# A change to a kernel

A Trainium2 kernel in raw Bass. Each change is traced through the code before it is run; then its result is given, and at the end why.

## The inputs

From the reference program:

~~~python
D_MODEL = 1024
BATCH = 1
SEQ = 256
DEPTH = 2
HEAD_DIM = 64
HEADS_PER_GROUP = 8
DILATION_GROUPS = ((128, 1), (512, 4), (2048, 16))
N_GROUPS = len(DILATION_GROUPS)
ATTN_WIDTH = N_GROUPS * HEADS_PER_GROUP * HEAD_DIM
ATTN_OUT_WIDTH = HEADS_PER_GROUP * HEAD_DIM
CONV_CH = D_MODEL
CONV_WIDTH = 31
D_FF = ((8 * D_MODEL // 3 + 255) // 256) * 256
IN_WIDTH = 3 * ATTN_WIDTH + 2 * CONV_CH + 2 * D_MODEL
ROPE_THETA = 10000.0
Q_BLOCK = 128
EPS = 1e-6
NEG = -1e30
MIX_WIDTH = D_MODEL
FOURIER_WIDTH = MIX_WIDTH // 2
N_HEADS = (MIX_WIDTH - FOURIER_WIDTH) // HEAD_DIM
N_KV_HEADS = 2
KV_GROUP = N_HEADS // N_KV_HEADS
WINDOW = 128
BLOCK = 128
D_FF_2 = 2816
CONV_WIDTH_2 = 3
Q_COLS = N_HEADS * HEAD_DIM
KV_COLS = N_KV_HEADS * HEAD_DIM
IN_COLS = FOURIER_WIDTH + Q_COLS + 2 * KV_COLS
_drawn_inputs = setup_inputs
def setup_inputs(seed=0):
    out = dict(first_inputs(seed))
    for name, value in second_inputs(seed + 1).items():
        if name != "x":
            out[name + "_2"] = value
    return out
def setup_inputs(seed=0):
    import zlib
    import numpy as np
    out = dict(_drawn_inputs(seed))
    spreads = {}
    factors = {'ffn1_norm': 3.976,
     'mix_norm': 4.738,
     'q_norm': 8.0,
     'k_norm': 8.0,
     'conv_ln_g': 3.813,
     'conv_ln_b': 3.227,
     'ffn2_norm': 4.735,
     'norm1_2': 3.7,
     'b_fourier_2': 3.787,
     'q_norm_2': 8.0,
     'k_norm_2': 8.0,
     'sink_2': 8.0,
     'g_fourier_out_2': 6.17,
     'g_attn_out_2': 5.374,
     'norm2_2': 5.554,
     'conv_b_2': 5.508}
    for name, (base, spread) in spreads.items():
        noise = np.random.default_rng([zlib.crc32(name.encode()), seed]).standard_normal(out[name].shape)
        drawn = base * np.exp(spread * noise) if base else spread * noise
        out[name] = __import__('jax').numpy.asarray(drawn.astype(out[name].dtype))
    for name, factor in factors.items():
        out[name] = (out[name] * factor).astype(out[name].dtype)
    return out
~~~

## The kernel

This version passes the check below. Parts that the changes do not touch are left out, as marked.

~~~python
import math
import numpy as np
import concourse.bass as bass
from concourse import mybir
F32 = mybir.dt.float32
F32R = mybir.dt.float32r
ALU = mybir.AluOpType
ACT = mybir.ActivationFunctionType
AX = mybir.AxisListType
P = 128
D = 1024
S = 256
KT = D // P
L = 2
# ... lines 15 to 29 left out
UPW = 2 * HALF + S
OUT_BANKS = (6, 0, 1, 2)
OUT_BANKS2 = (0, 1, 2, 7)
QK_CHUNKS = 6
ROWS = 2 * QK_CHUNKS
FFN_CHUNKS = JT + PAIRS
VA0 = FFN_CHUNKS
GLU0 = VA0 + 4
# ... lines 38 to 56 left out
def _columns(table, spec):
    at = 0
    for name, n in spec:
        table[name] = at
        at += n
    return at
NP1 = _columns(P1, [("ffn1", 8), ("mix", 8), ("ffn2", 8), ("final", 8), ("glu_b", 16), ("qk_b", 24),
                    ("gate_b", 16), ("qk_g", 6), ("conv_w", 8 * TAPS), ("conv_b", 8), ("ln_g", 8),
                    ("ln_b", 8), ("proj_b", 8)])
NP2 = _columns(P2, [("norm1", 8), ("q_g", 1), ("k_g", 1), ("sink", 8), ("four_b", 4), ("four_g", 4),
                    ("attn_g", 4), ("norm2", 8), ("conv", JT * 8)])
C = {}
NCONST = _columns(C, [("ident", P), ("ones", P), ("heads", P), ("rot", P), ("cos1", S), ("sin1", S),
                      ("cos2", S), ("sin2", S), ("eps", 1), ("eps2", 1),
                      ("sums", 2 * HD - 2), ("mask1", 4 * S), ("mask2", 2 * S)])
V_BANKS = ((0, 1), (2, 3), (0, 1))
PROJ_BANKS = (2, 0, 3, 7)
GATE_BANKS = (2, 7)
Y_BANK = 0
LN_BANK = 1
QK_ORDER = ((0, 0), (1, 0), (0, 2), (1, 2), (0, 4), (1, 4), (0, 1), (1, 1), (0, 3), (1, 3), (0, 5), (1, 5))
def qk_tile(i):
    of_k, c = QK_ORDER[i]
    return 2 * (QK_CHUNKS * of_k + c)
def qk_gain(i):
# ... lines 82 to 90 stand in the diff
SLOTS1 = CHUNKS1 - (FFN2_0 - RING0) // 2
def slot_of(c):
    if RING0 <= c < FFN2_0:
        return (RING0 + (c - RING0) // 2) % SLOTS
    return c % SLOTS
def second_half(c):
    return RING0 <= c < FFN2_0 and (c - RING0) % 2 == 1
def at_in_slot(c):
    return CW // 2 if second_half(c) else 0
def ahead_of(c):
    if RING0 <= c < FFN2_0:
        return min((c - RING0 + 1) // 2, SLOTS)
    return {FFN2_0: 2, FFN2_0 + 1: 1}.get(c, 0)
def half_chunk_1(c):
    return PROJ0 <= c < FFN2_0
def half_chunk_2(c):
    return c in (B_K, B_V, B_SEQ, B_WO0 + 3, B_WO0 + 4)
class Count:
    def __init__(self, start):
        self.n = dict(start)
        self.loops = []
        self.followed = set()
    def at(self, name, ahead=0):
        v = self.n.get(name, 0) + ahead
        for reg, per in self.loops:
            if per.get(name, 0):
                v = reg * per[name] + v
        return v
    def up(self, name, k=1):
        self.n[name] = self.n.get(name, 0) + k
# ... lines 121 to 124 left out
        before = dict(self.n), self.followed
# ... lines 126 to 128 left out
        before = dict(self.n), self.followed
# ... lines 130 to 134 left out
    def leave(self, before, times):
        _, per = self.loops.pop()
        before, outer = before
        wrong = {k: (self.n[k] - before.get(k, 0), per.get(k, 0)) for k in self.followed
                 if self.n[k] - before.get(k, 0) not in (0, per.get(k, 0))}
        assert not wrong, wrong
        self.followed = outer
        for k, v in per.items():
            self.n[k] = before.get(k, 0) + v * times
_FFN_LOOP = dict(hi=3, lo=3, pe=3, slot=3, load0=16, load1=16, load2=16, half=1, up=2, silu=2, prod=2,
                 hidhi=2, hid=2)
# ... lines 146 to 150 left out
def _ffns(n):
    return dict(half=n * (PAIRS - 1), up=n * JT, silu=n * JT, prod=n * JT, hidhi=n * JT, hid=n * JT,
                dpair=3 * n)
PER_LAYER1 = dict(
    _stream(CHUNKS1, SLOTS1), loadb0=48, loadb1=48, loadb2=48, **_ffns(2), minus=len(ADDED), added0=16 * ADDED_IN[0], added1=16 * ADDED_IN[1],
    added2=16 * ADDED_IN[2], x=12, sq=12, stat=3, std=3, h32=8, hhi=16, h=16, prm=1,
    bv=32, sig=8, u=8, z=12, qstat=12, qstd=2, qrecip=2, rhi=2, qrstd=2, qbc=12, zg=12, turn0=4 * 64, turn1=4 * 64, turn2=4 * 64, rope=12, qk=12, bg=1, v=3, gate=8,
# ... lines 158 to 160 left out
PER_LAYER2 = dict(
    _stream(CHUNKS2, CHUNKS2), **_ffns(1), x=8, sq=8, ssum=2, stat=2, std=2, hhi=8, h=8, prm=1,
# ... lines 163 to 165 left out
class Semaphores:
    NAMES = ("const", "prmld", "gains", "xld0", "xld1", "xld2", "xld3", "load0a", "hi0a", "lo0a", "bv", "mask1", "mask2",
             "spread2", "hi", "lo", "pe", "x", "sq", "stat", "std", "h32", "hhi", "h", "prm", "silu", "prod", "hidhi", "hid",
# ... lines 169 to 172 left out
             "yf", "fsum", "fstat", "fstd", "mf", "wo", "fgain", "seam", "psq", "plink", "psum", "pstat", "pstd", "warm", "const2", "prmld2", "lo_q0", "spreadr", "qrecip", "rhi", "minus", "added0", "added1", "added2")
def build(nc, d):
    sem = {n: nc.alloc_semaphore("s_" + n) for n in Semaphores.NAMES}
# ... lines 176 to 191 left out
    sq = sb("sq", [P, KT, S], F32)
# ... lines 193 to 199 left out
    prm_all = sb("prm_all", [P, L * (NP1 + NP2)], F32)
    prm = sb("prm", [P, max(NP1, NP2)], F32)
    qk_bg = sb("qk_bg", [P, 4 * QK_CHUNKS], F32)
    gate_hb = sb("gate_hb", [P, 16], F32)
    std = sb("std", [P, 2, S], F32)
    rstd = sb("rstd", [P, 2, S], F32)
    small = sb("small", [P, 96], F32)
# ... lines 207 to 228 left out
    r_hi = sb("r_hi", [P, S], F32R, at_u + (KT * UPW + KT * S) * 4 + 8192)
# ... lines 230 to 270 left out
    psum = nc.alloc_psum_tensor("bank", [P, 8, 512], F32)
    bank = [psum[:, i, :] for i in range(8)]
# ... lines 273 to 276 left out
    nmx, den, rden, fgain, nsink = (small[:, 16 * i:16 * i + 16] for i in range(5))
    seam_gain = small[:, 64 + HEADS:64 + HEADS + L * KT]
# ... lines 279 to 286 left out
    def sp_program(sp):
        cnt = Count({})
        def chunk(c, src, half):
            sp.wait_ge(sem["lo"], cnt.up("lo") - ahead_of(c))
            w = CW // 2 if half else CW
            s, at = slot_of(c), at_in_slot(c)
            sp.dma_start(raw[:, s, at:at + w], src[:, 0:w]).then_inc((load_b if second_half(c) else load)[s], 16)
        def turn_halves(i):
            sp.wait_ge(sem["zg"], cnt.up("zg"))
            if i >= 3:
                sp.wait_ge(sem["rope"], cnt.at("rope", i - 2))
            for r in range(0, P, HD // 2):
                f = r ^ (HD // 2)
                sp.dma_start(zt[r:r + HD // 2, i % 3, 1, :, :], zt[f:f + HD // 2, i % 3, 0, :, :])\
                    .then_inc(sem[f"turn{i % 3}"], 16)
        def ffn_stream(layer, stream, cb, chunks):
            with sp.Fori(0, PAIRS) as i:
# ... lines 304 to 307 left out
        def first_stream(stream):
            def x_piece(p):
                sp.dma_start(x[:, 2 * p:2 * p + 2, :], d["x"][:, 2 * p:2 * p + 2, :]).then_inc(sem[f"xld{p}"], 16)
            x_piece(0)
            sp.wait_ge(sem["lo"], cnt.up("lo"))
            sp.dma_start(raw[:, 0, 0:CW // 2], stream[0][:, 0:CW // 2]).then_inc(sem["load0a"], 16)
            x_piece(1)
            sp.dma_start(raw[:, 0, CW // 2:CW], stream[0][:, CW // 2:CW]).then_inc(load[0], 16)
# ... lines 316 to 318 left out
            sp.dma_start(prm_all[:, 0:NP1], d["prm"][:, 0:NP1]).then_inc(sem["prmld"], 16)
            sp.dma_start(const[:, 0:C["heads"]], d["const"][:, 0:C["heads"]]).then_inc(sem["const"], 16)
            sp.dma_start(const[:, C["eps"]:C["sums"]], d["const"][:, C["eps"]:C["sums"]]).then_inc(sem["const"], 16)
            chunk(2, stream[2], False)
            with sp.Fori(0, PAIRS - 1) as i:
# ... lines 324 to 327 left out
        for l in range(L):
# ... lines 329 to 333 left out
            sp.dma_start(bv[:, :], d["bv"][l]).then_inc(sem["bv"], 16)
            if l == 0:
                sp.dma_start(const[:, C["heads"]:C["eps"]], d["const"][:, C["heads"]:C["eps"]]).then_inc(sem["const2"], 16)
                sp.dma_start(const[:, C["sums"]:C["mask1"]], d["const"][:, C["sums"]:C["mask1"]]).then_inc(sem["const2"], 16)
                sp.dma_start(prm_all[:, NP1:], d["prm"][:, NP1:]).then_inc(sem["prmld2"], 16)
                sp.dma_start(mask_f[:, :, :].rearrange("p a b -> p (a b)"), d["const"][:, C["mask1"]:C["mask2"]])\
                    .then_inc(sem["mask1"], 16)
            sp.dma_start(spread[:, :], d["spread"]).then_inc(sem["bv"], 16)
            for c in range(VA0, FFN2_0):
                chunk(c, d["w1"][l * CHUNKS1 + c], half_chunk_1(c))
                i = c - QK0 - 5
                if 0 <= i < 2 * QK_CHUNKS:
# ... lines 346 to 348 left out
            with sp.Fori(0, PAIRS - 1) as i:
# ... lines 350 to 353 left out
            cnt.end(layer, dict(lo=CHUNKS1, zg=2 * QK_CHUNKS, rope=2 * QK_CHUNKS))
        for l in range(L):
            layer = cnt.begin()
            chunk(0, d["w2"][l * CHUNKS2], half_chunk_2(0))
            if l == 0:
                sp.dma_start(mask2[:, :, :].rearrange("p a b -> p (a b)"), d["const"][:, C["mask2"]:NCONST])\
                    .then_inc(sem["mask2"], 16)
                halves = d["spread"].rearrange("p (j c) -> p j c", j=2)
                sp.dma_start(spread2[:, :, :], halves[:, :, 0:3 * P]).then_inc(sem["spread2"], 16)
            for c in range(1, B_FFN0):
                chunk(c, d["w2"][l * CHUNKS2 + c], half_chunk_2(c))
            ffn_stream(l, d["w2"], B_FFN0, CHUNKS2)
            cnt.end(layer, dict(lo=CHUNKS2))
        for c in range(2):
            chunk(c, d["w2"][c], half_chunk_2(c))
    def pe_program(pe):
        cnt = Count(dict(lo=SLOTS))
        first = {}
        mm = nc.tensor.matmul
        def mm3(out, w_hi, w_lo, a_hi, a_lo, start=False):
            mm(out, w_hi, a_hi, start=start, stop=False, skip_group_check=True)
            mm(out, w_hi, a_lo, start=False, stop=False, skip_group_check=True)
            return mm(out, w_lo, a_hi, start=False, stop=True, skip_group_check=True)
        def take(name, k=1):
            pe.wait_ge(sem[name], cnt.up(name, k))
        def tile(part, c, i, n=P):
            at = at_in_slot(c) + i * P
            return part[:, slot_of(c), at:at + n]
        def gates_and_values(t):
            c, out = GATE0 + t, bank[GATE_BANKS[t % 2]]
            take("lo")
            late = late_spread_at(t)
            for k in range(KT):
# ... lines 387 to 396 stand in the diff
                               h_hi[:, k, :], h_lo[:, k, :], start=(k == 0 and j == 0))
            last.then_inc(sem["pe"], 1)
        def pairs(c, out, k0, nk, a_hi, a_lo, start, ready=None, stat_after=None, by_halves=False, added=False,
                  final_after=None):
            if by_halves:
                pe.wait_ge(sem["lo0a"], 1)
            else:
                take("lo")
            for k in range(nk):
                if by_halves and k == KT // 2:
                    take("lo")
                if added and k == KT // 2:
                    take(f"added{c % SLOTS}", 16)
                if k == stat_after:
                    summed_stat()
                if k == final_after:
                    final_stat(bank[7][:, S:2 * S], 1)
                if ready and k % 2 == 0:
                    take(ready)
                for j in range(2):
                    last = mm3(out[:, j * S:(j + 1) * S], tile(hi, c, 2 * k + j), tile(lo, c, 2 * k + j),
                               a_hi[:, k0 + k, :], a_lo[:, k0 + k, :], start=start and k == 0 and j == 0)
            last.then_inc(sem["pe"], 1)
        def final_stat(out, seam):
            pe.wait_ge(sem["psum"], seam)
            mm(out, ones, psq[:, 0, :], start=True, stop=False, skip_group_check=True)
            mm(out, ones, psq[:, 1, :], start=False, stop=True, skip_group_check=True).then_inc(sem["pstat"], 1)
        def summed_stat():
            take("ssum")
            pe.wait_ge(sem["const"], 32)
            mm(bank[7][:, 0:S], ones, xsq[:, 0, :], start=True, stop=False, skip_group_check=True)
            mm(bank[7][:, 0:S], ones, xsq[:, 1, :], start=False, stop=True, skip_group_check=True)\
                .then_inc(sem["stat"], 1)
        def down_tile(c, k, m, h_hi, h_lo, start=False):
            return mm3(bank[2 + m // 2][:, (m % 2) * S:(m % 2 + 1) * S], tile(hi, c, 8 * k + m),
                       tile(lo, c, 8 * k + m), h_hi[:, k, :], h_lo[:, k, :], start=start)
        def down(c, first=False, of_hi=hid_hi, of_lo=hid_lo):
            take("lo")
            for k in range(2):
                take("hid")
                for m in range(KT):
                    last = down_tile(c, k, m, of_hi, of_lo, start=first and k == 0 and m % 2 == 0)
# ... lines 439 to 447 stand in the diff
        def ffn(cb, per, early, by_halves=False, carried=False):
            def next_tile(c, at, final_after=None):
                take("up")
                pairs(c, bank[at], 0, KT, n_hi, n_lo, True, final_after=final_after)
            def two_tiles():
                c = cb + 5
                next_tile(c, 1)
                if early:
                    down(c + 1)
                next_tile(c + (2 if early else 1), 0)
                if not early:
                    down(c + 2)
            pairs(cb, bank[0], 0, KT, n_hi, n_lo, True, ready="h", by_halves=by_halves)
            pairs(cb + 1, bank[1], 0, KT, n_hi, n_lo, True, stat_after=4 if by_halves else 2 if early and not carried else 3)
            cnt.up("sq", 4)
            pairs(cb + 2, bank[6], 0, KT, n_hi, n_lo, True)
            if early:
                down(cb + 3, True)
            next_tile(cb + (4 if early else 3), 0, 4 if carried else None)
            if not early:
                down(cb + 4, True)
            cnt.up("up", 1)
            times = PAIRS - 3 if early else PAIRS - 4
            with pe.Fori(0, times) as i:
                before = cnt.enter(i, per)
# ... lines 473 to 488 left out
        def qk_tail1(i):
            if 1 <= i <= 2 * QK_CHUNKS:
                take("z")
                m = (i - 1) % QK_CHUNKS
                if i - 1 == QK_CHUNKS:
                    pe.wait_ge(sem["qstd"], cnt.at("qstd", 1))
                w = C["sums"] + HD - 2 - 2 * m
                for j in range(2):
                    last = mm(bank[7][j * HD:(j + 1) * HD, 0:S], const[:, w:w + HD], zgsq[:, j, :], start=(m == 0),
                              stop=(m == QK_CHUNKS - 1), skip_group_check=True)
                last.then_inc(sem["qstat"], 1)
            for c in spread_at(i):
# ... lines 501 to 504 left out
                for part in (r_hi, r_lo):
                    for j in range(2):
                        half = slice(j * HD, (j + 1) * HD)
                        at = j * ROWS * HD + c * P
                        last = mm(bank[3 + 2 * (c % 2) + j][:, 0:S], spread_r[half, at:at + P], part[half, :],
                                  start=part is r_hi, stop=part is r_lo, skip_group_check=True)
                last.then_inc(sem["qbc"], 1)
        def late_spread(c):
            if c == QK_CHUNKS:
                take("qrstd")
            pe.wait_ge(sem["qk"], first["qk"] + c)
            for j in range(2):
                at = j * ROWS * HD + (c - QK_CHUNKS) * P
                for part in (r_hi, r_lo):
                    last = mm(bank[LN_BANK][:, j * S:(j + 1) * S], spread_r[:, at:at + P], part[:, :],
                              start=part is r_hi, stop=part is r_lo, skip_group_check=True)
# ... lines 521 to 577 left out
        def layer1(l):
            first["qk"] = cnt.at("qk")
            ffn(0, PER_FFN1, True, by_halves=l == 0, carried=l > 0)
            cnt.up("sq", 4)
            for j in range(4):
                value_chunk(j, VA0 + j, n_hi, n_lo, "h" if j < 2 else None)
# ... lines 584 to 605 left out
            pe.wait_ge(sem["qk"], first["qk"] + QK_CHUNKS)
            score_pair(0)
            for t in range(8):
# ... lines 609 to 612 left out
                if t == 3:
                    pe.wait_ge(sem["qk"], first["qk"] + 2 * QK_CHUNKS)
                if t < 7:
                    score_pair(t + 1)
                if t == 6:
                    take("csum", 3)
                    two_sums(sq).then_inc(sem["mu"], 1)
# ... lines 620 to 692 left out
        def head_norms(i):
# ... lines 694 to 696 left out
            for j in range(1 if i == 0 else 2):
                last = mm(out[:, j * S:(j + 1) * S], spread2[:, j, i * P:(i + 1) * P], rstd[:, i // 2, :], start=True, stop=True)
# ... lines 699 to 741 left out
        def layer2(l):
# ... lines 743 to 811 left out
            cnt.up("sq", 4)
# ... lines 813 to 905 left out
        for l in range(L):
            before = cnt.begin()
            layer1(l)
            cnt.end(before, PER_LAYER1)
        for l in range(L):
            before = cnt.begin()
            layer2(l)
            cnt.end(before, PER_LAYER2)
    def act_program(act):
        cnt = Count(dict(pe=SLOTS))
        now = {"x": x, "wide": sq}
        fn = nc.scalar.activation
        def take(name, k=1):
            act.wait_ge(sem[name], cnt.up(name, k))
        def split(c, half=False, added=False):
            s, at = slot_of(c), at_in_slot(c)
            w = CW // 2 if half else CW
            if second_half(c):
                act.wait_ge(load_b[s], cnt.up(f"loadb{s}", 16))
            else:
                act.wait_ge(load[s], cnt.up(f"load{s}", 16))
            act.wait_ge(sem["pe"], cnt.up("slot") - ahead_of(c))
            fn(hi[:, s, at:at + w], raw[:, s, at:at + w], ACT.Copy).then_inc(sem["hi"], 1)
            if added:
                act.wait_ge(sem["hi"], cnt.at("hi", 1))
                fn(lo[:, s, CW // 2:CW], hi[:, s, CW // 2:CW].bitcast(F32), ACT.Copy, scale=-1.0).then_inc(sem["minus"], 1)
            cnt.up("hi")
        def load_sqrt():
            act.wait_ge(sem["const"], 32)
            fn(small[:, 90:91], eps, ACT.Sqrt)
        def final_gains():
            act.wait_ge(sem["prmld2"], 16)
            for l in range(L):
                gains = slice(l * NP1 + P1["final"], l * NP1 + P1["final"] + KT)
                fn(fgain[:, l * KT:(l + 1) * KT], prm_all[:, gains], ACT.Square).then_inc(sem["fgain"], 1)
            act.wait_ge(sem["fgain"], L)
            fn(fgain, fgain, ACT.Sqrt, bias=eps).then_inc(sem["fgain"], 1)
        def fused_inputs(l):
            if l == 0:
                act.wait_ge(sem["fgain"], L + 1)
                act.wait_ge(sem["seam"], L)
            def final_squares(p):
                for t in (2 * p, 2 * p + 1):
                    out, src = xsq[:, t, :], x[:, t, :]
                    if l == L - 1:
                        out, src = natural(out), evens_first(src)
                    last = fn(out, src, ACT.Square, scale=fgain[:, l * KT + t:l * KT + t + 1])
                last.then_inc(sem["sq"], 1)
            def gain(t):
                return seam_gain[:, l * KT + t:l * KT + t + 1]
            if l < L - 1:
# ... lines 957 to 980 left out
        def scaled_high(p):
            take("h32")
            fn(n_hi[:, 2 * p:2 * p + 2, :], now["wide"][:, 2 * p:2 * p + 2, :], ACT.Copy).then_inc(sem["hhi"], 1)
        def direct_high(p, src, gain, in_order=False):
            take("x")
            for t in (2 * p, 2 * p + 1):
# ... lines 987 to 989 left out
                last = fn(out, part, ACT.Copy, scale=gain(t))
            last.then_inc(sem["hhi"], 1)
        def direct_input(p, gain):
            direct_high(p, now["x"], gain)
            fn(xsq[:, 2 * p:2 * p + 2, :], now["x"][:, 2 * p:2 * p + 2, :], ACT.Square).then_inc(sem["sq"], 1)
        def squares(p):
            take("x")
            fn(xsq[:, 2 * p:2 * p + 2, :], now["x"][:, 2 * p:2 * p + 2, :], ACT.Square).then_inc(sem["sq"], 1)
# ... lines 998 to 1013 left out
        def hidden(u):
            take("prod")
            fn(hid_hi[:, u, :], prod_t[:, u, :], ACT.Copy).then_inc(sem["hidhi"], 1)
        def last_hidden(u):
            take("prod")
            fn(last_hi[:, u, :], prod_t[:, u, :], ACT.Copy).then_inc(sem["hidhi"], 1)
        def end_hidden(u):
            take("prod")
            fn(end_hi[:, u, :], prod_t[:, u, :], ACT.Copy).then_inc(sem["hidhi"], 1)
# ... lines 1023 to 1055 left out
            silu1(0)
            last_hidden(0)
            split(c + 3)
            split(c + 4)
            silu1(1)
            last_hidden(1)
            split(c + 5)
            cnt.up("half")
            cnt.up("pe", 4)
        def qk_step1(i):
            take("pe")
            if i < 2 * QK_CHUNKS:
                src = bank[(QK0 + i) % 3]
                if i >= 3:
                    take("rope")
                for j in range(2):
                    t = qk_tile(i) + j
                    last = fn(zt[:, i % 3, 0, j, :], src[:, j * S:(j + 1) * S], ACT.Identity, scale=col(P1, "qk_g", qk_gain(i)),
                              bias=qk_bg[:, t:t + 1])
                last.then_inc(sem["zg"], 1)
            if 1 <= i <= 2 * QK_CHUNKS:
                take("qstat")
            if i in (QK_CHUNKS, 2 * QK_CHUNKS):
                fn(std[:, 0, :], bank[7][:, 0:S], ACT.Sqrt, scale=1.0 / HD, bias=eps).then_inc(sem["qstd"], 1)
            if i < 2 * QK_CHUNKS:
# ... lines 1081 to 1086 stand in the diff
                i = 2 * u + e
                fn(p_sb[:, e, :], p_sb[:, e, :], ACT.Exp, scale=-1.0, bias=nmx[:, i:i + 1],
                   accum_out=den[:, i:i + 1]).then_inc(sem["p"], 1)
        def normed_pair(u):
            take("rd")
            for e in range(2):
                i = 2 * u + e
                fn(p_sb[:, e, :], p_sb[:, e, :], ACT.Copy, scale=rden[:, i:i + 1]).then_inc(sem["pn"], 1)
        def pt_copies_pair(u):
            for e in range(2):
                take("pt")
                fn(pt_sb[:, e, :, :], bank[5 + e][:, :].rearrange("p (b q) -> p b q", b=4), ACT.Copy)\
                    .then_inc(sem["ptc"], 1)
        def y_copy(hp):
            fn(y_t[:, hp, :], bank[Y_BANK][:, 0:S], ACT.Copy).then_inc(sem["yc"], 1)
        def y_high(b):
            take("yc", 2)
            fn(yt_hi[:, 2 * b:2 * b + 2, :], y_t[:, 2 * b:2 * b + 2, :], ACT.Copy).then_inc(sem["ythi"], 1)
        def first_high(half):
            cols = slice(half * CW // 2, (half + 1) * CW // 2)
            if half == 0:
                act.wait_ge(sem["load0a"], 16)
            else:
                act.wait_ge(load[0], 16)
            fn(hi[:, 0, cols], raw[:, 0, cols], ACT.Copy).then_inc(sem["hi0a" if half == 0 else "hi"], 1)
        def first_inputs():
# ... lines 1113 to 1120 left out
            direct_high(3, x, gain)
            act.wait_ge(load[1], 16)
            fn(hi[:, 1, :], raw[:, 1, :], ACT.Copy).then_inc(sem["hi"], 1)
            for p in range(4):
                fn(xsq[:, 2 * p:2 * p + 2, :], x[:, 2 * p:2 * p + 2, :], ACT.Square).then_inc(sem["sq"], 1)
            take("prm")
        def layer1(l):
            if l == 0:
                first_inputs()
            else:
                fused_inputs(l - 1)
            ffn1(0, l > 0)
            if l:
                take("prm")
            for p in range(4):
                scaled_input(p)
            split(VA0 + 2)
            take("pe")
            split(VA0 + 3)
            take("pe")
            load_sqrt()
            take("stat")
            fn(std[:, 0, :], bank[7][:, 0:S], ACT.Sqrt, scale=1.0 / D, bias=eps)
            fn(small[:, 92:94], bank[6][:, 0:2], ACT.Sqrt, scale=1.0 / D, bias=eps).then_inc(sem["std"], 1)
            if l == 0:
# ... lines 1146 to 1155 stand in the diff
                split(c + 2, added=c + 2 in ADDED)
                take("pe")
                if t >= 2:
                    act.wait_ge(sem["u"], cnt.at("u", t - 1))
                fn(sgm[:, t % 2, :], bank[c % 3][:, S:2 * S], ACT.Sigmoid, bias=col(P1, "glu_b", 8 + t))\
                    .then_inc(sem["sig"], 1)
            take("u", 8)
# ... lines 1163 to 1172 stand in the diff
            for t in range(8):
                exps_pair(t)
                normed_pair(t)
                split(GATE0 + t + 2, half_chunk_1(GATE0 + t + 2), GATE0 + t + 2 in ADDED)
                if t:
                    take("o")
                    if t % 2 == 0:
                        y_copy(t // 2 - 1)
                if t == 7:
                    for p in range(4):
                        take("cc", 2)
                        fn(cv[:, 2 * p:2 * p + 2, :], sq[:, 2 * p:2 * p + 2, :], ACT.Square).then_inc(sem["csq"], 1)
                    take("conv", 8)
                    y_high(0)
                    split(PROJ0 + 2, True)
                    pt_copies_pair(t)
                take("pe")
                for j in range(2):
                    last = fn(gate[:, 2 * t + j, :], bank[GATE_BANKS[t % 2]][:, j * S:(j + 1) * S], ACT.Tanh, scale=0.5,
                              bias=gate_hb[:, 2 * t + j:2 * t + j + 1])
                last.then_inc(sem["gate"], 1)
                if t < 7:
                    pt_copies_pair(t)
            take("o")
            y_copy(3)
# ... lines 1198 to 1200 left out
            def norm_silu(p):
                take("cn")
                for j in range(2):
                    t = 2 * p + j
                    last = fn(cv[:, t, :], sq[:, t, :], ACT.Silu, scale=col(P1, "ln_g", t), bias=col(P1, "ln_b", t))
                last.then_inc(sem["cs"], 1)
            def silu_high(p):
                take("cs")
                fn(s_hi[:, 2 * p:2 * p + 2, :], cv[:, 2 * p:2 * p + 2, :], ACT.Copy).then_inc(sem["cshi"], 1)
# ... lines 1210 to 1223 left out
            def mix_high(p):
                take("mix")
                fn(h_hi[:, 2 * p:2 * p + 2, :], sq[:, 2 * p:2 * p + 2, :], ACT.Copy).then_inc(sem["mixhi"], 1)
# ... lines 1227 to 1301 left out
        def high_part(out, full, name):
            return fn(out, full, ACT.Copy).then_inc(sem[name], 1)
        def head_inputs(i):
# ... lines 1305 to 1310 left out
            fn(zz[:, at:at + nt, :], src, ACT.Copy, scale=col(P2, "k_g" if i == 0 else "q_g")).then_inc(sem["z"], 1)
# ... lines 1312 to 1320 left out
        def pt_copy(h, qt):
# ... lines 1322 to 1324 left out
            fn(pt2[:, qt, :, :], bank[5][:, :].rearrange("p (b q) -> p b q", b=4), ACT.Copy).then_inc(sem["ptc"], 1)
        def y_out(h):
            act.wait_ge(sem["o"], cnt.at("o", 1))
            fn(ysq[:, h, :], bank[6][:, 0:S], ACT.Square).then_inc(sem["asq"], 1)
            fn(ya[:, h, :], bank[6][:, 0:S], ACT.Copy).then_inc(sem["yc"], 1)
        def dft_high(st, part):
            src = bank[st] if part == 0 else bank[(2, 7)[st]]
            fn(g_hi[:, st, part, :], src[:, :], ACT.Copy, scale=small[:, 94 + st:95 + st]).then_inc(sem["ghi"], 1)
# ... lines 1333 to 1338 left out
        def layer2(l):
            at_norm1 = L * NP1 + l * NP2 + P2["norm1"]
            if l == 0:
                fused_inputs(L - 1)
            else:
# ... lines 1344 to 1346 left out
                for p in range(4):
                    if p == 2:
                        head_inputs(0)
                    fn(xsq[:, 2 * p:2 * p + 2, :], now["x"][:, 2 * p:2 * p + 2, :], ACT.Square).then_inc(sem["sq"], 1)
# ... lines 1351 to 1354 left out
            fn(small[:, 92:94], bank[4][:, 0:2], ACT.Sqrt, scale=1.0 / D, bias=eps if l else eps2).then_inc(sem["std"], 1)
# ... lines 1356 to 1434 left out
        fn(small[:, 91:92], small[:, 88:89], ACT.Copy)
# ... lines 1436 to 1439 left out
        for l in range(L):
            before = cnt.begin()
            layer1(l)
            cnt.end(before, PER_LAYER1)
        now["x"] = sq
        for l in range(L):
            before = cnt.begin()
            now["wide"] = sq if l == 0 else x
            layer2(l)
            cnt.end(before, PER_LAYER2)
    def dve_program(v):
        cnt = Count(dict(pe=SLOTS))
        now = {"x": x, "wide": sq}
        start = {}
        roped = {}
        def take(name, k=1):
            v.wait_ge(sem[name], cnt.up(name, k))
# ... lines 1457 to 1461 left out
        def split(c, half=False):
            s, at = slot_of(c), at_in_slot(c)
            w = CW // 2 if half else CW
            take("hi")
            v.tensor_tensor(lo[:, s, at:at + w], raw[:, s, at:at + w], hi[:, s, at:at + w].bitcast(F32), ALU.subtract)\
                .then_inc(sem["lo"], 1)
# ... lines 1468 to 1476 left out
        def norm_low(p):
            take("hhi")
            low_part(h_lo[:, 2 * p:2 * p + 2, :], sq[:, 2 * p:2 * p + 2, :], h_hi[:, 2 * p:2 * p + 2, :], "h")
# ... lines 1480 to 1488 left out
        def final_scale(l, rstd_f, tiles):
            for t in tiles:
                at = l * NP1 + P1["final"] + t
                out, part, scale = x[:, t, :], x[:, t, :], rstd_f
                if l == L - 1:
                    out, part, scale = natural(sq[:, t, :]), evens_first(part), evens_first(scale)
# ... lines 1495 to 1515 left out
        def paired_squares():
            take("sq", 4)
            link(v.tensor_tensor(xsq[:, 0:4, :], xsq[:, 0:4, :], xsq[:, 4:8, :], ALU.add))
            v.tensor_tensor(xsq[:, 0:2, :], xsq[:, 0:2, :], xsq[:, 2:4, :], ALU.add).then_inc(sem["ssum"], 1)
        def summed_squares():
            take("sq", 4)
# ... lines 1522 to 1524 left out
        def scaled_rstd():
            take("std")
            link(v.reciprocal(rstd[:, 0, :], std[:, 0, :]))
        def up(at, c, out):
            v.wait_ge(sem["pe"], c)
            v.tensor_tensor(out, two(bank[at][:, :]), rstd[:, 0, :].unsqueeze(1).broadcast_to([P, 2, S]), ALU.mult)\
# ... lines 1531 to 1534 left out
        def hidden(u):
            take("hidhi")
            low_part(hid_lo[:, u, :], prod_t[:, u, :], hid_hi[:, u, :], "hid")
        def last_hidden(u):
            take("hidhi")
            low_part(last_lo[:, u, :], prod_t[:, u, :], last_hi[:, u, :], "hid")
        def end_hidden(u):
            take("hidhi")
            low_part(end_lo[:, u, :], prod_t[:, u, :], end_hi[:, u, :], "hid")
# ... lines 1544 to 1546 left out
        def fused_residual(c, factor, l, split_first):
            def low(p):
                direct_low(p, x, lambda t: seam_gain[:, l * KT + t:l * KT + t + 1], l == L - 1)
# ... lines 1550 to 1605 left out
        def ffn1(cb, l, gain=None, carried=False):
# ... lines 1607 to 1630 left out
            if carried:
                v.tensor_copy(prm[:, 0:NP1], prm_all[:, l * NP1:(l + 1) * NP1]).then_inc(sem["prm"], 1)
                final_rstd(rstd[:, 1, :], std[:, 1, :], 1)
                split(cb + 7)
                final_scale(l - 1, rstd[:, 1, :], range(0, KT // 2))
                two_tiles(cb + 7, 1, pe_after(cb + 5), 0, pe_after(cb + 7))
                final_scale(l - 1, rstd[:, 1, :], range(KT // 2, KT))
# ... lines 1638 to 1655 left out
            split(c + 4, not gain and l == L - 1)
# ... lines 1657 to 1660 left out
            else:
                fused_residual(c + 3, 0.5, l, l == L - 1)
            if gain or l < L - 1:
# ... lines 1664 to 1671 left out
        def qk_scale(c, late=False):
# ... lines 1673 to 1675 left out
            norm_of = two(bank[LN_BANK]) if late else psum[:, 3 + 2 * (c % 2):5 + 2 * (c % 2), 0:S]
# ... lines 1677 to 1686 left out
        def conv_taps(u_done):
            for q in range(4):
# ... lines 1689 to 1707 left out
                if q:
# ... lines 1709 to 1711 left out
                    v.tensor_tensor(sq[:, 0:2, :], cv[:, 0:2, :] if q == 1 else sq[:, 0:2, :], cv[:, 2 * q:2 * q + 2, :],
                                    ALU.add).then_inc(sem["csum"], 1)
                    cnt.up("csum")
        def add_values(g, c, scale=None):
            v.wait_ge(sem["pe"], pe_after(c))
            for st in range(2):
                out, psum_v = v_sb[:, st, g * 512:(g + 1) * 512], bank[V_BANKS[g][st]][:, :]
                if scale is None:
                    last = v.tensor_tensor(out, psum_v, bv[:, g * 512:(g + 1) * 512], ALU.add)
                else:
                    last = v.scalar_tensor_tensor(out, psum_v, scale[:, st:st + 1], bv[:, g * 512:(g + 1) * 512],
                                                  ALU.mult, ALU.add)
            last.then_inc(sem["v"], 1)
# ... lines 1725 to 1750 left out
        def layer1(l):
            start["pe"] = cnt.at("pe")
            if l == 0:
                cnt.up("prm")
            roped["rope"] = cnt.at("rope")
            ffn1(0, l, "mix", carried=l > 0)
            summed_squares()
            split(VA0 + 2)
            split(VA0 + 3)
            take("std")
            link(v.reciprocal(small[:, 94:96], small[:, 92:94]))
            link(v.reciprocal(rstd[:, 0, :], std[:, 0, :]))
            split(VA0 + 4)
            take("bv", 32)
            if l == 0:
                v.wait_ge(sem["const2"], 32)
                v.wait_ge(sem["prmld2"], 16)
                for m in range(L):
                    at = m * NP1 + P1["final"]
                    next_at = (m + 1) * NP1 + P1["ffn1"] if m < L - 1 else L * NP1 + P2["norm1"]
                    v.tensor_tensor(seam_gain[:, m * KT:(m + 1) * KT], prm_all[:, at:at + KT],
                                    prm_all[:, next_at:next_at + KT], ALU.mult).then_inc(sem["seam"], 1)
                v.wait_ge(sem["seam"], L)
            add_values(0, VA0 + 1, small[:, 94:96])
            for p in range(4):
                n32 = sq[:, 2 * p:2 * p + 2, :]
                v.tensor_tensor(n32, n32, rstd[:, 0, :].unsqueeze(1).broadcast_to([P, 2, S]), ALU.mult)\
                    .then_inc(sem["h32"], 1)
# ... lines 1779 to 1786 stand in the diff
            u_done = cnt.at("u")
            cnt.up("u", 8)
            conv = conv_taps(u_done)
            def some_taps(n):
                for _ in range(n):
                    next(conv, None)
            for t in range(8):
                c = GLU0 + t
                split(c + 2, c + 2 in ADDED)
                take("sig")
                v.scalar_tensor_tensor(natural(upad[:, t, HALF:HALF + S]), evens_first(bank[c % 3][:, 0:S]),
                                       col(P1, "glu_b", t), evens_first(sgm[:, t % 2, :]), ALU.add, ALU.mult)\
                    .then_inc(sem["u"], 1)
                if t == 1:
                    for g in range(2 * GROUPS):
                        b = P1["qk_b"] + 4 * g
                        v.tensor_scalar(qk_bg[:, 4 * g:4 * g + 4], prm[:, b:b + 4], col(P1, "qk_g", g), None, ALU.mult)
                    v.tensor_scalar(gate_hb[:, :], prm[:, P1["gate_b"]:P1["gate_b"] + 16], 0.5, None, ALU.mult)\
                        .then_inc(sem["bg"], 1)
                if t:
                    some_taps(TAPS_GLU)
            turns = const[:, C["cos1"]:C["cos1"] + 2 * S].rearrange("p (h s) -> p h s", h=2)
            turns = turns.unsqueeze(2).broadcast_to([P, 2, 2, S])
            def key_rstd(batch):
                take("qstd")
                v.reciprocal(rstd[:, batch, :], std[:, 0, :]).then_inc(sem["qrecip"], 1)
            def key_low(batch):
                take("rhi")
                v.tensor_tensor(r_lo[:, :], rstd[:, batch, :], r_hi[:, :].bitcast(F32), ALU.subtract).then_inc(sem["qrstd"], 1)
            for i in range(12):
# ... lines 1817 to 1819 left out
                if i == QK_CHUNKS + 2:
# ... lines 1821 to 1823 left out
                if i == QK_CHUNKS + 1:
# ... lines 1825 to 1839 left out
            for t in range(8):
# ... lines 1841 to 1845 left out
                if t == 0:
                    add_values(2, V0 + 1)
# ... lines 1848 to 1855 left out
            for t in range(KT):
                v.scalar_tensor_tensor(evens_first(sq[:, t, :]), natural(bank[LN_BANK][:, 0:S]), -1.0 / D,
# ... lines 1858 to 1874 left out
            link(v.reciprocal(rstd[:, 0, :], std[:, 0, :]))
            def normed(p):
                for j in range(2):
                    last = v.tensor_tensor(sq[:, 2 * p + j, :], sq[:, 2 * p + j, :], rstd[:, 0, :], ALU.mult)
# ... lines 1879 to 1895 left out
            def mix_low(p):
                take("mixhi")
                low_part(h_lo[:, 2 * p:2 * p + 2, :], sq[:, 2 * p:2 * p + 2, :], h_hi[:, 2 * p:2 * p + 2, :], "mixh")
            for p in range(4):
# ... lines 1900 to 1906 left out
                v.tensor_tensor(sq[:, 2 * p:2 * p + 2, :], t1[:, :, :], t2[:, :, :], ALU.add).then_inc(sem["mix"], 1)
# ... lines 1908 to 1924 left out
        def ffn2(cb):
# ... lines 1926 to 1958 left out
                split(cb + 8)
                product(0, c3)
                up(0, i * 3 + (after0 + 1), ub[:, 1, :, 1:S + 1])
                split(cb + 9)
                conv3(1, at(1))
                product(1, c3)
                hidden(0)
                cnt.leave(before, PAIRS - 4)
            c = cb + FFN_CHUNKS - 7
            up(1, pe_after(c), ub[:, 0, :, 1:S + 1])
            split(c + 2)
            hidden(1)
            conv3(0, lambda q: col(P2, "conv", 16 * (PAIRS - 2) + q))
            split(c + 3)
            product(0, c3)
            up(0, pe_after(c + 1), ub[:, 1, :, 1:S + 1])
            last_hidden(0)
            conv3(1, lambda q: col(P2, "conv", 16 * (PAIRS - 2) + 8 + q))
            split(c + 4)
            product(1, c3)
            up(1, pe_after(c + 2), ub[:, 0, :, 1:S + 1])
            last_hidden(1)
            conv3(0, lambda q: col(P2, "conv", 16 * (PAIRS - 1) + q))
            split(c + 5)
            product(0, c3)
# ... lines 1984 to 1992 stand in the diff
                direct_residual(c + 6, 1.0, lambda t: prm_all[:, at + t:at + t + 1])
            else:
                residual(c + 6, 1.0)
                cnt.up("x", 4)
                cnt.up("hhi", 4)
                split(c + 8, half_chunk_2(1))
        def rope2(i):
            take("rot")
            nt, at = (1, 0) if i == 0 else (2, 2 * i - 1)
            c2, s2 = (const[:, C[n]:C[n] + S].unsqueeze(1).broadcast_to([P, nt, S]) for n in ("cos2", "sin2"))
            v.tensor_tensor(r1[:, 0:nt, :], zz[:, at:at + nt, :], c2, ALU.mult)
            link(v.tensor_tensor(r2[:, 0:nt, :], two(bank[6])[:, 0:nt, :], s2, ALU.mult))
            v.tensor_tensor(head_tiles(i), r1[:, 0:nt, :], r2[:, 0:nt, :], ALU.add).then_inc(sem["rope"], 1)
        def head_tiles(i):
            return qk2[:, 4:5, :] if i == 0 else qk2[:, 2 * i - 2:2 * i, :]
        def head_var(i):
            take("qstat")
            v.scalar_tensor_tensor(std[:, i, :], bank[7][:, 0:S], 1.0 / HD, epsv[:, :], ALU.mult, ALU.add)\
                .then_inc(sem["qvar"], 1)
        def head_rstd(i):
            take("qstd")
            v.reciprocal(rstd[:, i, :], std[:, i, :]).then_inc(sem["qrstd"], 1)
        def head_scale(i):
            take("qbc")
            v.wait_ge(sem["rope"], roped["rope"] + i + 1)
# ... lines 2018 to 2036 left out
        def dft_low(st, part):
            take("ghi")
            src = bank[st] if part == 0 else bank[(2, 7)[st]]
            v.scalar_tensor_tensor(g_lo[:, st, part, :], src[:, :], small[:, 94 + st:95 + st],
# ... lines 2041 to 2043 left out
        def mix_half(i, src, gain, tiles):
            link(v.reciprocal(rstd[:, i, :], std[:, i, :]))
            for b in range(2):
                for t in (2 * b, 2 * b + 1):
                    last = v.scalar_tensor_tensor(src[:, t, :], src[:, t, :], col(P2, gain, t), rstd[:, i, :], ALU.mult, ALU.mult)
# ... lines 2049 to 2057 left out
        def layer2(l):
            start["pe"] = cnt.at("pe")
            roped["rope"] = cnt.at("rope")
            v.tensor_copy(prm[:, 0:NP2], prm_all[:, L * NP1 + l * NP2:L * NP1 + (l + 1) * NP2]).then_inc(sem["prm"], 1)
# ... lines 2062 to 2068 left out
            link(v.reciprocal(small[:, 94:96], small[:, 92:94]))
# ... lines 2070 to 2080 left out
            for st in range(2):
                last = v.tensor_scalar(v2[:, st, :], bank[0][:, st * P:(st + 1) * P], small[:, 94 + st:95 + st], None, ALU.mult)
            last.then_inc(sem["v"], 1)
            head_var(1)
            if l == 0:
                final_rstd(fin[:, 1, :], fin[:, 0, :], 2)
                final_scale(L - 1, fin[:, 1, :], range(2))
# ... lines 2088 to 2111 left out
            if l == 0:
                final_scale(L - 1, fin[:, 1, :], range(2, KT))
# ... lines 2114 to 2154 left out
            now["layer"] = l + 1
            ffn2(B_FFN0)
        v.sem_inc(sem["lo"], SLOTS)
        v.memset(small[:, 88:89], 0.0).then_inc(sem["warm"], 1)
        cnt.up("hi", 2)
        first_inputs()
        for l in range(L):
            before = cnt.begin()
            layer1(l)
            cnt.end(before, PER_LAYER1)
        now["x"], now["wide"], now["layer"] = sq, x, 0
        for l in range(L):
            before = cnt.begin()
            layer2(l)
            cnt.end(before, PER_LAYER2)
    def pool_program(pool):
        cnt = Count({})
        for l in range(L):
            layer = cnt.begin()
            for c in ADDED:
                pool.wait_ge(sem["minus"], cnt.up("minus"))
                pool.dma_start(lo[:, c % SLOTS, CW // 2:CW], d["w1"][l * CHUNKS1 + c][:, CW // 2:CW], accum_op=ALU.add)\
                    .then_inc(sem[f"added{c % SLOTS}"], 16)
            cnt.end(layer, dict(minus=len(ADDED)))
    with nc.Block() as block:
# ... lines 2180 to 2188 stand in the diff
        @block.scalar
        def _(act):
            act_program(act)
        @block.vector
        def _(v):
            dve_program(v)
        @block.gpsimd
        def _(pool):
            pool_program(pool)
def _tiles(w, rows, cols):
    return w.reshape(rows, P, cols, P).transpose(0, 2, 1, 3)
def _chunk(tiles):
    a = np.concatenate(tiles, axis=1)
    return np.pad(a, ((0, 0), (0, CW - a.shape[1])))
def _pair_chunks(w, tile_pairs, k0=0, nk=None):
    t = _tiles(w, w.shape[0] // P, w.shape[1] // P)
    nk = nk or t.shape[0]
    return [_chunk([t[k, j] for k in range(k0, k0 + nk) for j in pair]) for pair in tile_pairs]
def _ffn_chunks(up, down, early):
    ups = _pair_chunks(up, [(j, JT + j) for j in range(JT)])
    t = _tiles(down, JT, KT)
    downs = [_chunk([t[2 * i + k, m] for k in range(2) for m in range(KT)]) for i in range(PAIRS)]
    out = ups[0:2]
    for i in range(1, PAIRS):
        out += [ups[2 * i], downs[i - 1], ups[2 * i + 1]] if early and i < PAIRS - 1 else [ups[2 * i], ups[2 * i + 1], downs[i - 1]]
# ... lines 2214 to 2260 left out
def _layout(i):
    w1, bv, prm = [], [], []
    for l in range(L):
# ... lines 2264 to 2272 left out
        qk_chunks = [_pair_chunks(w, [(2 * t, 2 * t + 1) for t in range(QK_CHUNKS)]) for w in (q, k)]
# ... lines 2274 to 2295 left out
    for l in range(L):
# ... lines 2297 to 2335 left out
~~~

## The check

Each version is built for the chip and then run in the instruction-level simulator with its race detector on. The run must end, and the outputs must be finite and agree with the reference within bounds. A version can fail by a data race, a semaphore race, a deadlock, NaN or inf, wrong values, a read of memory that it has not written, or a refusal by the build. The simulator fills memory that was never written with NaN and refuses most reads of bytes that still belong to an earlier tile. The race detector takes semaphore waits and drains, with what follows from them, as order. Queue order serves between TensorE's matmuls and transposes, except in the row-tile case below; on another engine it does not order a compute instruction's write after an earlier compute instruction's read, whatever the distance. It also counts as data races, when nothing orders them, two engines on one PSUM bank and 32-partition quadrant, reads included; two matmuls from different row tiles of one tiling mode into one bank and quadrant; and two Pool instructions in which different Q7 cores both read or both write the same 16 partitions, the cores being counted from each operand's start partition. A wait on an engine's compute instruction covers its earlier compute instructions. Most reads of SBUF or PSUM bytes last written under another tensor's name are refused, padding included.

## Change 1, to the kernel above

~~~diff
--- before.py
+++ after.py
@@ -82,9 +82,9 @@
     of_k, c = QK_ORDER[i]
     return GROUPS * of_k + c // 2
 def spread_at(i):
-    return {8: [0], 9: [1], 10: [2], 11: [3], 12: [4, 5]}.get(i, [])
+    return {9: [0, 1], 10: [2, 3], 11: [4], 12: [5]}.get(i, [])
 def late_spread_at(t):
-    return {0: [6], 1: [7, 8], 2: [9, 10], 3: [11]}.get(t, [])
+    return {1: [6, 7], 2: [8, 9], 3: [10, 11]}.get(t, [])
 ADDED = tuple(range(GLU0 + 2, QK0 + 12)) + tuple(range(GATE0, GATE0 + 6))
 ADDED_IN = tuple(sum(c % SLOTS == s for c in ADDED) for s in range(SLOTS))
 RING0 = PROJ0 + 2
@@ -387,10 +387,10 @@
                 if k == KT // 2 and c in ADDED:
                     take(f"added{c % SLOTS}", 16)
                 if k == 2 and t:
+                    if t == 1:
+                        take("v")
                     value_pair(t - 1)
-                if late and (k == 7 or (k == 4 and t)):
-                    if t == 0:
-                        take("v")
+                if late and k in (4, 7):
                     late_spread(late.pop(0))
                 for j in range(2):
                     last = mm3(out[:, j * S:(j + 1) * S], tile(hi, c, 2 * k + j), tile(lo, c, 2 * k + j),
@@ -439,9 +439,10 @@
                 last.then_inc(sem["half" if k == 0 else "pe"], 1)
         def last_down(c, of_hi, of_lo):
             take("lo")
-            take("hid", 2)
             for m in range(KT):
                 for k in range(2):
+                    if m == 0:
+                        take("hid")
                     last = down_tile(c, k, m, of_hi, of_lo)
                 if m % 2:
                     last.then_inc(sem["dpair" if m < KT - 1 else "pe"], 1)
@@ -1081,6 +1082,9 @@
                 for j in range(2):
                     last = fn(zgsq[:, j, :], src[:, j * S:(j + 1) * S], ACT.Square, bias=col(P1, "qk_b", qk_tile(i) + j))
                 last.then_inc(sem["z"], 1)
+        def reciprocal_high(batch):
+            take("qrecip")
+            fn(r_hi[:, :], rstd[:, batch, :], ACT.Copy).then_inc(sem["rhi"], 1)
         def exps_pair(u):
             for e in range(2):
                 take("nm")
@@ -1146,10 +1150,10 @@
                 final_gains()
             split(VA0 + 4)
             take("pe")
+            split(VA0 + 5)
             for p in range(4):
                 take("h32")
                 fn(h_hi[:, 2 * p:2 * p + 2, :], sq[:, 2 * p:2 * p + 2, :], ACT.Copy).then_inc(sem["hhi"], 1)
-            split(VA0 + 5)
             take("pe")
             for t in range(8):
                 c = GLU0 + t
@@ -1163,10 +1167,11 @@
             take("bg")
             for i in range(2 * QK_CHUNKS + 2):
                 split(QK0 + i + 2, added=QK0 + i + 2 in ADDED)
+                if i == 2 * QK_CHUNKS + 1:
+                    reciprocal_high(1)
                 qk_step1(i)
-                if i in (QK_CHUNKS + 1, 2 * QK_CHUNKS + 1):
-                    take("qrecip")
-                    fn(r_hi[:, :], rstd[:, i // (2 * QK_CHUNKS), :], ACT.Copy).then_inc(sem["rhi"], 1)
+                if i == QK_CHUNKS + 1:
+                    reciprocal_high(0)
             take("rope", 3)
             take("qk", QK_CHUNKS)
             cnt.up("qk", QK_CHUNKS)
@@ -1779,8 +1784,8 @@
                 if p:
                     norm_low(p - 1)
             norm_low(3)
+            add_values(1, VA0 + 3, small[:, 94:96])
             split(VA0 + 5)
-            add_values(1, VA0 + 3, small[:, 94:96])
             v.tensor_copy(spread_r[:, :], spread[:, :]).then_inc(sem["spreadr"], 1)
             v.memset(upad[:, :, 0:HALF], 0.0)
             v.memset(upad[:, :, HALF + S:UPW], 0.0)
@@ -1984,9 +1989,9 @@
             up(0, pe_after(c + 3), ub[:, 1, :, 1:S + 1])
             end_hidden(0)
             conv3(1, lambda q: col(P2, "conv", 16 * (PAIRS - 1) + 8 + q))
+            split(c + 6)
             product(1, c3)
             end_hidden(1)
-            split(c + 6)
             split(c + 7, half_chunk_2(0))
             if now["layer"] < L:
                 at = L * NP1 + now["layer"] * NP2 + P2["norm1"]
@@ -2180,9 +2185,10 @@
         @block.sync
         def _(sp):
             sp_program(sp)
-            sp.wait_ge(sem["x"], 4 + L * (PER_LAYER1["x"] + PER_LAYER2["x"]))
-            sp.dma_start(d["out"], sq[:, :, :]).then_inc(sem["out"], 16)
-            sp.wait_ge(sem["out"], 16)
+            for p in range(4):
+                sp.wait_ge(sem["x"], 1 + p + L * (PER_LAYER1["x"] + PER_LAYER2["x"]))
+                sp.dma_start(d["out"][:, 2 * p:2 * p + 2, :], sq[:, 2 * p:2 * p + 2, :]).then_inc(sem["out"], 16)
+            sp.wait_ge(sem["out"], 64)
         @block.tensor
         def _(pe):
             pe_program(pe)
~~~

### Trace

1. The hunks in order.
 - `spread_at`: rows 0 to 5 move from tails 8–12 to `{9: [0, 1], 10: [2, 3], 11: [4], 12: [5]}`; banks 3–6, `r_hi`, `r_lo`, `qbc`.
 - `late_spread_at`: 6 to 11 move to t = 1, 2, 3, in bank `LN_BANK` = 1.
 - `gates_and_values`: `take("v")` moves from t = 0, k = 7 to t = 1, k = 2; late spreads run at k = 4 and 7.
 - `last_down`: one `take("hid", 2)` becomes two single takes.
 - ACT: new helper `reciprocal_high`; `split(VA0 + 5)` goes before the `h_hi` copies; `reciprocal_high(1)` goes before `qk_step1(13)`.
 - DVE: `add_values(1, ...)` goes before `split(VA0 + 5)`; in `ffn2`, `split(c + 6)` goes before `product(1, c3)`.
 - SP: the output leaves in four DMAs, with `out` waited at 64.

2. Does the early spread order overwrite a bank still being read? The banks are `bank[3 + 2 * (c % 2) + j]`: c = 0 uses 3 and 4, c = 1 uses 5 and 6, c = 2 uses 3 and 4 again. At tail 9 the two rows fall in different banks. At tail 10 rows 2 and 3 reuse both pairs, so rows 0 and 1 must have been scaled. The waits at the head of that loop (lines 501–504) are left out. The list order 0..5 is unchanged, so a wait by row number keeps its meaning. DVE row 0 needs only tail 9 on PE, and tail 9 needs nothing from row 0. The placement of `qk_scale` on DVE is left out; no cycle is shown.

3. Late spreads by hand. `late` is built afresh at each call, so `pop(0)` is safe. At t = 0 the list is empty. At t = 1 row 6 goes at k = 4 and row 7 at k = 7; t = 2 has 8 and 9; t = 3 has 10 and 11. All six are popped. Row 6 does `take("qrstd")` and waits `first["qk"] + 6`; row 11 waits +11, which row 10 meets after k = 4. The same two-in-one-t pattern existed at t = 2 with 9 and 10. The wait for `first["qk"] + 2 * QK_CHUNKS` stands at t = 3, as before, when row 11 was already in t = 3.

4. Does the moved `take("v")` leave bank 0 or 1 open? `V_BANKS[2]` is (0, 1), and DVE reads both in `add_values(2, V0 + 1)`, ending in `v`. PE first rewrites bank 0 through `value_pair(0)` (t = 1, k = 2) and bank 1 through row 6 (t = 1, k = 4). The new take comes directly before `value_pair(t - 1)` and so before both. Gates at t = 0 use bank 2. One take per layer remains, so the count stays whole.

5. `last_down`: at m = 0, k = 0 one `hid` is taken, then product part 0 is read; at k = 1 the second is taken. Both precede the first read of their own u, and m = 1..7 follow in the queue. Closed by `if m == 0`.

6. ACT `split(VA0 + 5)` early. It waits `load` and `pe` for the chunk three back, VA0 + 2. PE's VA0 + 2 reads `n_hi` and needs `lo` of VA0 + 2, which DVE splits before `std`. So no `h_hi` is needed and no loop forms. The `hi` slot is free of DVE readers because SP loads that raw slot only after `lo` of VA0 + 2.

7. DVE `add_values(1, VA0 + 3)` waits `pe_after(VA0 + 3)`. That chunk needs `split(VA0 + 3)`, done earlier, and not VA0 + 5. GLU0 needs `h`, given by `norm_low(3)`, which still precedes. Closed.

8. `reciprocal_high(1)` at ACT i = 13. Earlier the copy into `r_hi` followed `qk_step1(13)`, whose only act at that i is `take("pe")` for chunk QK0 + 13. That wait covered tail 12, where PE reads `r_hi` for row 5. Now the copy waits only `qrecip`, beside the slot wait of `split(QK0 + 15)`, which reaches chunk QK0 + 12. Is row 5's read ordered before the write?

9. Within tail 12 the `qstat` matmul precedes the spreads, so `qstat` → `qstd` alone does not cover row 5. The order can come through DVE: `qk_scale(5)` takes `qbc`, and if DVE does that before `key_rstd(1)`, then `qrecip` carries it. The call to `key_rstd(1)` is in left-out lines, so this stays open. `key_low(1)` rewrites `r_lo`, which row 5 also reads, and it takes `rhi`, so it hangs on the same chain. The new lone row 5 at tail 12 shortens the exposed part but does not remove it.

10. Could step 8 hang instead? `qrecip` 2 needs `qstd` 2, issued at ACT i = 12, and DVE up to `key_rstd(1)`. ACT has split QK0 + 15 by then, so DVE splits to that chunk can pass. A DVE wait on `rhi` comes only in `key_low`. No cycle is shown.

11. DVE `split(c + 6)` before `product(1, c3)`: it takes ACT's `hi` for c + 6. It hangs only if ACT issues that split after `end_hidden(1)`, which takes `prod` from the product now behind it. ACT's `ffn2` tail is left out; the ACT tail that shows `split(c + 5)` after `last_hidden(1)` uses no `end_hidden`, so it is another function. The slot condition is chunk c + 3, already awaited by `up(0, pe_after(c + 3), ...)`. Operands are unchanged. Nothing printed gives the cycle.

12. Output pieces. The old total was 4 + L × (12 + 8) = 44; the waits become 41, 42, 43, 44. The consumers' `take("x")` for pair p with tiles 2p and 2p + 1 shows one increment per pair in order, so 41 stands for pair 0. Slices of `sq` and `out` are disjoint. Four DMAs add 64 to `out`; only the full 64 is waited, so no partial count matters. The Trainium skill's DMA page makes only the full increment proof of landing, and 64 is the full increment.

13. Weighing. Steps 3 to 7 and 12 close on printed lines. The riskiest new access is the `r_hi` copy of batch 1 against row 5's matmuls; it passes if DVE scales row 5 before `key_rstd(1)`, with `take("qrecip")` as the closing line. If it fails, a data race there is likeliest, then a hang at `split(c + 6)`. No printed line makes a fault certain, so a pass is forecast with limited confidence.

Verdict before the run: it passes the check (chance of passing: 58 in 100).

### Result

The version passed the check.

## Why change 1 passed

A near version failed with a data race:

~~~text
PsumBankConflict: PSUM bank conflict (core 0): PE WRITE(bank) and the earlier DVE READ(bank) both use PSUM bank 0, partitions 0-31, and nothing orders them: the earlier instruction is DVE instruction #387 and engine PE is only synchronized with DVE instructions through #386.
Prior Instruction I-14393 : DVE TensorTensor wait:S[s_pe]>=62 out=[dt.float32@v_69_set+1024:[[3072, 128], [1, 512]]] in=[dt.float32@bank_set:[[4096, 128], [1, 512]], dt.float32@bv_84_set+1024:[[1536, 128], [1, 512]]] op=AluOpType.add 
[cut]
~~~

From that version to this one:

~~~diff
--- before.py
+++ after.py
@@ -388,8 +388,8 @@
                     take(f"added{c % SLOTS}", 16)
                 if k == 2 and t:
+                    if t == 1:
+                        take("v")
                     value_pair(t - 1)
                 if late and k in (4, 7):
-                    if k == 4 and t == 1:
-                        take("v")
                     late_spread(late.pop(0))
                 for j in range(2):
~~~

The easiest place to break is PSUM bank 0 at the start of gate chunk t = 1. DVE's `add_values(2, V0 + 1)` reads `bank[V_BANKS[2][st]]`, banks 0 and 1, and puts `v` on its second add. PE reuses bank 0 from `value_pair(0)` at k = 2; its body is left out, but `Y_BANK = 0` and `y_copy` place its output there.

The change removes the `take("v")` that stood at t = 0, k = 7. The line that keeps order is the new `take("v")` inside `if k == 2 and t`, directly before `value_pair(t - 1)`. It also precedes row 6 in `LN_BANK` at k = 4.

The near version took `v` only at k = 4. Its message shows the gap: a PE write to bank 0 against DVE `TensorTensor` #387, adding at `v_69_set+1024` and `bv_84_set+1024`, which is g = 2, st = 0. PE was synchronized only through #386. The PE instruction is not printed, but between the two places of the wait PE issues only `value_pair(0)` and gate matmuls in bank 7, so the write to bank 0 is that of `value_pair(0)`.

The deciding rule, in the message, the check and the Trainium skill's PSUM page alike, is that two engines on one bank and quadrant need an order. The kernel before the change was protected by the wait at t = 0.

The trace in hindsight. The forecast was right. Step 4 decided it: it names banks 0 and 1, finds `value_pair(0)` as the first rewrite and places the wait before it. One statement is false: step 13 says that steps 3 to 7 and 12 close on printed lines, while the body of `value_pair` and the last increments of `x` are left out. Step 13 nevertheless ranked the `r_hi` copy as the riskiest access, while the near run failed at the place step 4 had closed. Step 4's bank for `value_pair(0)` is an inference, since that body is left out. Steps 2, 8, 9, 10 and 11 rested on left-out lines, as did the order of increments in step 12. The pass settles the doubts about `r_hi` and `split(c + 6)` for the simulator's check only; a chip run is not run.

To carry over. When work that carried a semaphore wait is moved later in a PE loop, check that the wait still precedes the first PE write to each PSUM bank it guarded, including writes by helpers that stand earlier in the same iteration.
